# A change to a kernel

A Trainium2 kernel in raw Bass. Each change is traced through the code before it is run; then its result is given, and at the end why.

## The inputs

From the reference program:

~~~python
D_MODEL = 1024
BATCH = 1
SEQ = 512
DEPTH = 2
N_Q_HEADS = 8
N_KV_HEADS = 2
HEAD_DIM = 64
Q_GROUP = N_Q_HEADS // N_KV_HEADS
WINDOW = 128
BLOCK = 128
ROPE_THETA = 500000.0
ROT_DIM = HEAD_DIM // 4
ATTN_WIDTH = N_Q_HEADS * HEAD_DIM
KV_WIDTH = N_KV_HEADS * HEAD_DIM
NEG_INF = -1e30
CONV_WIDTH = D_MODEL // 2
CONV_K = 3
SSM_WIDTH = D_MODEL // 2
SSM_GROUP = 16
SSM_GROUPS = SSM_WIDTH // SSM_GROUP
SSM_STATE = 64
DT_MIN = 1e-3
DT_MAX = 1e-1
N_BRANCH = 3
GATE_WIDTH = N_BRANCH * D_MODEL
FFN_HIDDEN = -(-8 * D_MODEL // (3 * 256)) * 256
NORM_EPS = 1e-6
IN_SIZES = (ATTN_WIDTH, KV_WIDTH, KV_WIDTH, CONV_WIDTH, CONV_WIDTH, CONV_WIDTH, SSM_WIDTH, GATE_WIDTH)
IN_COLS = sum(IN_SIZES)
IN_SPLITS = tuple(int(v) for v in np.cumsum(IN_SIZES)[:-1])
DEPTH_2 = 1
V_DIM = 2 * HEAD_DIM
N_HEADS = D_MODEL // V_DIM
D_QK = 2 * N_HEADS * HEAD_DIM
D_V = N_HEADS * V_DIM
D_CONV = D_MODEL
CONV_WIDTH_2 = 31
D_FF = 4 * D_MODEL
N_BRANCH_2 = 2
N_MOD = 6
Q_BLOCK = 128
def setup_inputs(seed=0):
    out = dict(first_inputs(seed))
    for name, value in second_inputs(seed + 1).items():
        if name != "x":
            out[name + "_2"] = value
    return out
def setup_inputs(seed=0):
    import zlib
    import numpy as np
    out = dict(_drawn_inputs(seed))
    spreads = {}
    factors = {'ssm_a_re': 200.0,
     'lambda_q2_2': 8.0,
     'lambda_k2_2': 8.0,
     'b_gate': 4.754,
     'attn_sinks': 3.469,
     'ssm_a_im': 40.224,
     'ssm_b_re': 55.024,
     'ssm_b_im': 55.296,
     'ssm_c_re': 56.288,
     'ssm_c_im': 55.144,
     'ssm_log_dt': 44.096}
    for name, (base, spread) in spreads.items():
        noise = np.random.default_rng([zlib.crc32(name.encode()), seed]).standard_normal(out[name].shape)
        drawn = base * np.exp(spread * noise) if base else spread * noise
        out[name] = __import__('jax').numpy.asarray(drawn.astype(out[name].dtype))
    for name, factor in factors.items():
        out[name] = (out[name] * factor).astype(out[name].dtype)
    return out
~~~

## The kernel

This version passes the check below. Parts that the changes do not touch are left out, as marked.

~~~python
import concourse.bass as bass
from concourse import mybir
from contextlib import ExitStack, contextmanager
import itertools
import math
F32 = mybir.dt.float32
F32R = mybir.dt.float32r
ALU = mybir.AluOpType
ACT = mybir.ActivationFunctionType
AX = mybir.AxisListType
P = 128
T = 512
NB = T // P
D = 1024
KD = D // P
DEPTH = 2
EPS = 1e-6
UNIT = 1024
SLOTS = 4
AHEAD = SLOTS - 1
# ... lines 21 to 67 left out
    def done(self, ins):
        ins.then_inc(self.sem, 1)
        self.k += 1
        self.eng.wait_ge(self.sem, self.base + self.k)
@contextmanager
def rounds(eng, n, counts):
    start = {c: c.k for c in counts}
    with eng.Fori(0, n) as i:
# ... lines 76 to 78 left out
        for c, per in counts.items():
            assert c.k == per, (c.sem, c.k, per)
    for c, per in counts.items():
        c.base, c.k = 0, start[c] + n * per
def build(nc, d):
    with ExitStack() as top:
# ... lines 85 to 93 left out
        raw = sb(top, "raw", [P, SLOTS, UNIT])
        w_hi = sb(top, "w_hi", [P, SLOTS, UNIT], F32R)
        w_lo = sb(top, "w_lo", [P, SLOTS, UNIT], F32R)
# ... lines 97 to 106 left out
        (a_hi, a_hi_32), (a_lo, a_lo_32), (b_hi, b_hi_32), (b_lo, b_lo_32), (c_pair, c_pair_32) = (
            both_kinds(n) for n in ("a_hi", "a_lo", "b_hi", "b_lo", "c_pair"))
        mod_t = sb(top, "mod", [P, 48])
        mod = mod_t[:, :]
        ffn_gains = mod_t[:, 32:48]
        norm_gains = sb(top, "norm_gains", [P, 2, KD])
        ps = top.enter_context(nc.psum_tensor("ps", [P, 8, T], F32))
# ... lines 114 to 120 left out
        raw_in = [sem(f"raw_in{s}") for s in range(SLOTS)]
        hi_done = [sem(f"hi_done{s}") for s in range(SLOTS)]
        lo_done = [sem(f"lo_done{s}") for s in range(SLOTS)]
        used = [sem(f"used{s}") for s in range(SLOTS)]
        slot_sems = raw_in + hi_done + lo_done + used
# ... lines 126 to 147 left out
        def phase_end(*sets):
            for sems in sets:
                nums = sorted(s.num for s in sems)
                assert nums == list(range(nums[0], nums[-1] + 1))
                nc.sync.sem_clear(range(nums[0], nums[-1] + 1))
        before = [0]
        def place(u, turn0):
            return (before[0] + u) % SLOTS, turn0 + (before[0] + u) // SLOTS
        def load_unit(sp, u, src, turn0=0):
            s, turn = place(u, turn0)
            if not (isinstance(turn, int) and turn == 0):
                sp.wait_ge(lo_done[s], turn)
            k, n = src.shape[0] // P, src.shape[1]
            dst = raw[:, s, :].rearrange("p (k n) -> p k n", k=k)
            assert k * n == UNIT
            sp.dma_start(dst, src.rearrange("(k p) n -> p k n", p=P)).then_inc(raw_in[s], 16)
        def round_unit(act, u, turn0=0):
            s, turn = place(u, turn0)
            act.wait_ge(raw_in[s], 16 * (turn + 1))
            if not (isinstance(turn, int) and turn == 0):
                act.wait_ge(used[s], turn)
            act.activation(w_hi[:, s, :], raw[:, s, :], ACT.Copy).then_inc(hi_done[s], 1)
        def rest_unit(pool, u, turn0=0):
            s, turn = place(u, turn0)
            pool.wait_ge(hi_done[s], turn + 1)
            for at in (0, UNIT // 2):
                here = slice(at, at + UNIT // 2)
                ins = pool.tensor_tensor(w_lo[:, s, here], raw[:, s, here], w_hi[:, s, here].bitcast(F32), ALU.subtract)
            ins.then_inc(lo_done[s], 1)
        def multiply_unit(pe, u, outs, rhs, first, last, turn0=0, only=None, ready=None, between=None,
                          tile_done=None):
            s, turn = place(u, turn0)
            if not only:
                pe.wait_ge(lo_done[s], turn + 1)
# ... lines 182 to 199 left out
        def multiplied(eng, u, turn0=0):
            s, turn = place(u, turn0)
            eng.wait_ge(used[s], turn + 1)
# ... lines 203 to 205 left out
        def dve_add_squares(dve, steps, sq, before=0, turn=0):
            dve.wait_ge(squares, before + 1)
            for kt in range(1, KD):
                dve.wait_ge(squares, before + kt + 1)
                (steps if kt < KD - 1 else Count(dve, square_sum, turn)).done(
                    dve.tensor_tensor(sq[:, 0, :], sq[:, 0, :], sq[:, kt, :], ALU.add))
        def pe_sum(pe, sq, bank, sem_in=None, value=0, n_sq=1):
# ... lines 213 to 219 left out
        def dve_mean(dve, bank, turn, c_mean, width=NB, div=D):
            dve.wait_ge(sums_done, turn + 1)
            c_mean.done(dve.tensor_scalar(rstd[:, 0:width], ps[:, bank, 0:width], 1.0 / div, EPS, ALU.mult, ALU.add))
        def pool_rsqrt(pool, turn, width=NB):
            pool.wait_ge(mean_done, turn + 1)
            pool.tensor_tensor(rstd[:, 0:width], rstd[:, 0:width], neg_half[:, 0:width], ALU.pow).then_inc(rstd_done, 1)
        def pe_spread(pe, src, bank, sem_in, turn):
            pe.wait_ge(sem_in, turn + 1)
# ... lines 228 to 231 left out
        def act_rest(act, tiles, gain, h_hi, sq, ready):
            for kt in tiles:
                ready(kt)
                act.activation(h_hi[:, kt, :], x[:, kt, :], ACT.Identity, scale=gain[:, kt:kt + 1], bias=0.0)\
# ... lines 236 to 238 left out
        def dve_rest(dve, steps, tiles, gain, h_hi, h_lo, sq, total=0):
            for n, kt in enumerate(tiles):
                dve.wait_ge(h_hi_done, n + 1)
                dve.scalar_tensor_tensor(h_lo[:, kt, :], x[:, kt, :], gain[:, kt:kt + 1], h_hi[:, kt, :].bitcast(F32),
                                         ALU.mult, ALU.subtract).then_inc(h_lo_done, 1)
# ... lines 244 to 255 left out
        def act_next(act, tiles, gain, hi, sq, ready):
            for kt in tiles:
                ready(kt)
                act.activation(hi[:, kt, :], x[:, kt, :], ACT.Identity, scale=gain[:, kt:kt + 1], bias=0.0).then_inc(next_hi, 1)
                act.activation(sq[kt], x[:, kt, :], ACT.Square).then_inc(next_square, 1)
        def dve_next(dve, steps, tiles, gain, hi, lo, sq):
            for kt in tiles:
                dve.wait_ge(next_hi, kt + 1)
                steps.done(dve.scalar_tensor_tensor(lo[:, kt, :], x[:, kt, :], gain[:, kt:kt + 1],
                                                    hi[:, kt, :].bitcast(F32), ALU.mult, ALU.subtract))
# ... lines 266 to 279 left out
        def dve_normed_rest(dve, tiles, before, src, h_hi, h_lo):
            for kt in tiles:
                dve.wait_ge(h_hi_done, before + kt + 1)
                dve.tensor_tensor(h_lo[:, kt, :], src[:, kt, :], h_hi[:, kt, :].bitcast(F32), ALU.subtract)\
# ... lines 284 to 286 left out
        def pe_norm(pe, sq, turn=0):
            pe_sum(pe, sq, SUM_BANK, square_sum, turn + 1)
            pe_spread(pe, rstd, SPREAD_BANK, rstd_done, turn)
# ... lines 290 to 346 left out
        kdup = sem("kdup")
# ... lines 348 to 393 left out
        h_rounded = sem("h_rounded")
        h_made = sem("h_made")
# ... lines 396 to 414 left out
        ada_in = [sem(f"ada_in{k}") for k in range(2)]
        squared, mixed, m1_kept, s_made = lag_full, c_powers, b_powers, lags_done
        t_made, t_round, t_rest = bu_half, bu_full, ssm_x
# ... lines 418 to 423 stand in the diff
            parts, part_kept]
        in_ffn = [sem("ffn_" + n) for n in (
            'x_ready', 'row_kept', 'scaled', 'next_hi', 'next_square', 'dve_step', 'squares', 'square_sum',
# ... lines 427 to 442 left out
        def mixer1(l, loaded, rounded, following):
            rest = range(4, KD) if l else range(KD)
            gain = gains[:, KD * l:KD * l + KD]
            next_gain = gains[:, KD * (DEPTH + l):KD * (DEPTH + l) + KD]
            with ExitStack() as st:
# ... lines 448 to 461 left out
                bias = biases[:, l, :]
# ... lines 463 to 497 left out
                with nc.Block(no_gpsimd_drain=True) as block:
                    @block.sync
                    def _(sp):
# ... lines 501 to 534 left out
                        for n in range(SLOTS):
                            load_unit(sp, UNITS1 + n, following(n))
                    @block.gpsimd
                    def _(pool):
                        fractions_at = {START1[SINES_AT_0 + 1]: 0}
                        fractions_at.update({START1[gi] + AHEAD: ct for gi, ct in ANGLES_AT.items() if ct})
                        for un in range(UNITS1 + AHEAD):
                            if un == SLOTS:
                                pool_rsqrt(pool, 0)
                            if un in fractions_at:
                                pool.wait_ge(arg_done, fractions_at[un] + 1)
                                pool.tensor_tensor(arg, argr, arg, ALU.subtract).then_inc(frac_done, 1)
# ... lines 547 to 549 left out
                    def _(pe):
# ... lines 551 to 554 left out
                        def matrices(ct):
# ... lines 556 to 566 left out
                            for j in range(4):
                                r = slice(32 * j, 32 * j + 32)
# ... lines 569 to 574 left out
                        def inputs(ct):
# ... lines 576 to 578 left out
                            for half in range(2):
                                if half:
                                    pe.wait_ge(bu_half, ct + 1)
                                for part in range(2):
                                    for n in range(STEP):
                                        for j in (half, half + 2):
                                            r = slice(32 * j, 32 * j + 32)
# ... lines 586 to 603 left out
                        def scores(a):
# ... lines 605 to 608 left out
                            for hh in range(GROUP):
                                h = GROUP * g + hh
                                r = slice(64 * (h % 2), 64 * (h % 2) + 64)
# ... lines 612 to 626 left out
                        def values(a):
                            n, g = ITEMS[a]
                            pe.wait_ge(pt_done, a + 1)
                            for tile in range(2):
                                for b, half in itertools.product(range(0 if n else 1, 2), range(2)):
                                    hh = 2 * half + tile
                                    r = slice(64 * half, 64 * half + 64)
# ... lines 634 to 637 left out
                        for gi, (name, p) in enumerate(G1):
# ... lines 639 to 641 left out
                            if 0 <= a < 8:
                                if a == 0:
                                    pe.wait_ge(kdup, 32)
# ... lines 645 to 671 left out
                            for i in range(n_u):
                                def ready(k):
                                    if gi == 0 and 4 * i + k in rest:
                                        pe.wait_ge(h_lo_done, rest.index(4 * i + k) + 1)
                                    if gi == 2:
                                        pe.wait_ge(h_lo_done, len(rest) + 4 * i + k + 1)
# ... lines 678 to 724 left out
                    def _(act):
                        step = Count(act, act_step)
                        ahead = [rounded]
                        def prefetch(n):
                            while ahead[0] < min(n, UNITS1 + AHEAD):
                                round_unit(act, ahead[0])
                                ahead[0] += 1
                        def rounded_x(tiles):
                            for kt in tiles:
                                act.wait_ge(x_in[kt], 16)
                                act.activation(h_hi[:, kt, :], x[:, kt, :], ACT.Identity, scale=gain[:, kt:kt + 1], bias=0.0)\
# ... lines 736 to 761 left out
                        else:
                            act_rest(act, rest, gain, h_hi, ga, lambda kt: act.wait_ge(x_ready, rest.index(kt) + 1))
# ... lines 764 to 828 left out
                        act.wait_ge(h_lo_done, len(rest) + KD)
                        for gi, (name, p) in enumerate(G1):
# ... lines 831 to 849 left out
                            if gi == KV_AT + 4:
                                act.wait_ge(c7_free, 1)
                                act.dma_start(k[64:128, 0, :], k[0:64, 0, :]).then_inc(kdup, 16)
                                act.dma_start(k[0:64, 1, :], k[64:128, 1, :]).then_inc(kdup, 16)
# ... lines 854 to 875 left out
                            elif name in ("gc", "ga", "gs"):
# ... lines 877 to 887 left out
                                step.done(act.activation(dst[:, 0, :], src[:, 0, :], ACT.Tanh, scale=0.5,
                                                         bias=bias[:, b:b + 1]))
                                act.activation(dst[:, 1, :], src[:, 1, :], ACT.Tanh, scale=0.5,
                                               bias=bias[:, b + 1:b + 2]).then_inc(done, 1)
# ... lines 892 to 904 left out
                    def _(dve):
# ... lines 906 to 984 left out
                        def rests_x(tiles):
                            for kt in tiles:
                                dve.wait_ge(h_hi_done, kt + 1)
                                dve.scalar_tensor_tensor(h_lo[:, kt, :], x[:, kt, :], gain[:, kt:kt + 1],
                                                         h_hi[:, kt, :].bitcast(F32), ALU.mult, ALU.subtract).then_inc(h_lo_done, 1)
# ... lines 990 to 1018 left out
                        def scale_u(p):
                            emptied(dve, p)
                            both = u[:, 2 * p:2 * p + 2, :]
# ... lines 1022 to 1029 left out
                        dve.wait_ge(h_lo_done, len(rest) + KD)
# ... lines 1031 to 1235 left out
        def ffn1(l, loaded, rounded, following):
# ... lines 1237 to 1247 left out
            rest = range(6, KD)
# ... lines 1249 to 1251 left out
            h_hi, h_lo, sq = b_hi, b_lo, a_hi_32
            with ExitStack() as st:
# ... lines 1254 to 1264 left out
                with nc.Block(no_gpsimd_drain=True) as block:
                    @block.sync
                    def _(sp):
                        def load_up(c, u, turn0, i):
                            rows = slice(512 * (i % 2), 512 * (i % 2) + 512)
                            load_unit(sp, u, d["w_ffn_in"][l, rows, bass.ds(c * 256 + (FFN if i >= 2 else 0), 256)], turn0)
                        def load_down(c, u, turn0, i):
                            cols = slice(512 * i, 512 * i + 512)
# ... lines 1273 to 1310 left out
                        for n in range(SLOTS):
                            load_unit(sp, total + n, following(n))
                    @block.gpsimd
                    def _(pool):
                        for n in range(rounded, first_u):
                            if n == SLOTS:
# ... lines 1317 to 1321 left out
                        for n in range(last_u - per, total + AHEAD):
                            rest_unit(pool, n)
                    @block.tensor
                    def _(pe):
                        h = [(h_hi[:, i, :], h_lo[:, i, :]) for i in range(KD)]
                        def go_up(c, u, turn0, i):
# ... lines 1328 to 1331 left out
                            def ready(kt):
                                if isinstance(c, int) and c == 0 and i < 2 and 4 * k + kt in rest:
                                    pe.wait_ge(h_lo_done, rest.index(4 * k + kt) + 1)
                                if isinstance(c, int) and c == 1 and i < 2:
                                    pe.wait_ge(h_lo_done, len(rest) + 4 * k + kt + 1)
# ... lines 1337 to 1366 left out
                        for n in range(ups):
                            if n == ups - 1:
                                pe.wait_ge(down_free, 2 * (last - 1))
                                pe.wait_ge(ada_used, ADA_BLOCKS)
                                for b in range(ADA_BLOCKS // 2):
                                    g = slice(32 * (b % 4), 32 * (b % 4) + 32)
# ... lines 1373 to 1395 left out
                    def _(act):
                        act_rest(act, rest, gain, h_hi, sq, lambda kt: act.wait_ge(x_ready, rest.index(kt) + 1))
                        for n in range(rounded, SLOTS):
                            round_unit(act, n)
# ... lines 1400 to 1413 left out
                        def chunk(c, u, turn0, parity):
                            for n in range(per):
                                round_unit(act, u + n + ahead, turn0)
# ... lines 1417 to 1430 left out
                        round_unit(act, SLOTS)
                        multiplied(act, 2)
                        act_normed(act, range(0, 4), sq, h_hi)
                        round_unit(act, SLOTS + 1)
# ... lines 1435 to 1443 left out
                        for n in range(ups):
                            round_unit(act, last_u + n + ahead)
# ... lines 1446 to 1452 left out
                        for n in range(last_u + ups + ahead, total + 2):
                            round_unit(act, n)
# ... lines 1455 to 1458 left out
                        round_unit(act, total + 2)
# ... lines 1460 to 1462 left out
                    def _(dve):
# ... lines 1464 to 1466 left out
                        for kt in rest:
                            Count(dve, x_ready, rest.index(kt)).done(
                                tt(x[:, kt, :], x[:, kt, :], ps[:, LAST_MIX_BANK + kt - 6, :], ALU.add))
                        dve_rest(dve, step, rest, gain, h_hi, h_lo, sq, 4)
# ... lines 1471 to 1489 left out
                        def hidden_rest(c, parity):
                            dve.wait_ge(hid_hi_done, c + 1)
                            hl.done(tt(hid_lo[:, parity, :, :], act_in[:, :, :], hid_hi[:, parity, :, :].bitcast(F32),
                                       ALU.subtract))
# ... lines 1494 to 1518 left out
                        dve_normed_rest(dve, range(0, 4), len(rest), sq, h_hi, h_lo)
# ... lines 1520 to 1522 left out
                        dve_normed_rest(dve, range(4, KD), len(rest), sq, h_hi, h_lo)
# ... lines 1524 to 1539 left out
                        for at, n in ((0, 16), (16, 8)):
                            there = l * (2 * ADA_BLOCKS) + at
                            dst, b, src = mod[:, there:there + n], b_ada[:, at:at + n], ps[:, 6, at:at + n]
# ... lines 1543 to 1567 left out
        def ffn2(hid, act_in, sums_w, raw_d, spare):
# ... lines 1569 to 1575 left out
            sq, sums = c_pair_32, a_hi_32
            hf, t_hi, t_lo = c_pair_32, a_lo, c_pair
            one, two = sums_w[:, 0, :], sums_w[:, 1, :]
            m1, u2, u3, u5 = (spare[:, i // 2, i % 2, :].rearrange("p (q t) -> p q t", q=2) for i in range(4))
# ... lines 1580 to 1589 stand in the diff
                      M7: quarter(0, 1), M3: by_tile(two)}
            def squared_by(s):
                return 2 * s + 2
# ... lines 1593 to 1596 left out
                    per_down * mixes + p - tail
            def sync(sp):
                def load_pair(s, k):
# ... lines 1600 to 1606 stand in the diff
                    out, q = divmod(n % per_down, 2)
                    if s == mixes:
                        out = 1 - out
                    if n >= 2:
                        sp.wait_ge(lo_dve, n - 1)
# ... lines 1612 to 1625 stand in the diff
                    if r + 1 < mixes:
                        sp.wait_ge(lo_pool, products * r + lo_of[M2])
                        sp.wait_ge(s_made, 4 * r + 4)
                        load_pair(r + 2, 1)
                        sp.wait_ge(lo_pool, products * r + lo_of[M7])
                        load_pair(r + 2, 0)
# ... lines 1632 to 1643 left out
            def gpsimd(pool):
                for n in range(AHEAD, SLOTS):
                    rest_unit(pool, n)
                for r in range(mixes):
                    for j in (M1, M4, M2, M6, M5, M7, M3):
# ... lines 1649 to 1651 left out
                        for q in range(2):
                            at = slice(512 * q, 512 * q + 512)
                            ins = pool.tensor_tensor(by_tile(w_lo[:, s, at]), source[j][:, 4 * q:4 * q + 4, :],
                                                     by_tile(w_hi[:, s, at].bitcast(F32)), ALU.subtract)
# ... lines 1656 to 1661 left out
            def tensor(pe):
                half = [slice(0, 256), slice(256, 512)]
                low, high = range(4), range(4, 8)
                def of_h(tiles, t):
                    return [(b_hi[:, i, half[t]], b_lo[:, i, half[t]]) for i in tiles]
                def of_t(tiles, t):
                    return [(t_hi[:, i, half[t]], t_lo[:, i, half[t]]) for i in tiles]
# ... lines 1669 to 1684 left out
                def down(p, s, q, start, stop, first_bank=4, tile_done=None):
                    pe.wait_ge(lo_dve, down_number(p) + 1)
                    slot = w_slot(p)
# ... lines 1688 to 1690 left out
                    for o in range(4):
                        out = ps[:, first_bank + o, :].rearrange("p (h t) -> p h t", h=2)
                        for m in range(2):
                            at = m * 512 + o * P
                            wh, wl = w_hi[:, slot, at:at + P], w_lo[:, slot, at:at + P]
# ... lines 1696 to 1701 left out
                h = [(b_hi[:, i, :], b_lo[:, i, :]) for i in range(KD)]
                for u in range(SLOTS):
# ... lines 1704 to 1709 left out
                for r in range(mixes):
                    if r == 0:
                        pe.wait_ge(th_done, 1)
                    else:
                        pe.wait_ge(mixed, 7 * (r - 1) + C11)
# ... lines 1715 to 1721 stand in the diff
                    pe.wait_ge(m1_kept, r + 1)
                    product(r, M2)
                    pe.wait_ge(hid_lo_done, halves_by(r))
# ... lines 1725 to 1727 left out
                        pe.wait_ge(down_free, 2 * r)
                    down(pieces * r + D0A, r, 0, True, False)
                    down(pieces * r + D0B, r, 1, False, True)
# ... lines 1731 to 1736 stand in the diff
                    pe.wait_ge(down_free, 2 * r + 1)
                    down(pieces * r + D1A, r, 0, True, False)
                    pe.wait_ge(mixed, 7 * r + U5)
# ... lines 1740 to 1746 left out
                down(tail + 3, mixes, 1, False, True, first_bank=0, tile_done=down_tile)
                pe.wait_ge(square_sum, 1)
                pe.wait_ge(squares, KD)
# ... lines 1750 to 1756 stand in the diff
                        p = pieces_rounded[0]
                        r, j = divmod(p, pieces)
                        s = w_slot(p)
                        if p < SLOTS:
                            multiplied(act, p)
                        else:
                            act.wait_ge(piece_used, p - SLOTS + 1)
                        if p >= tail or j in (D0A, D0B, D1A, D1B):
                            n_down = down_number(p)
                            act.wait_ge(d_in[n_down % 2], 16 * (n_down // 2 + 1))
                            act.activation(w_hi[:, s, :], raw_d[:, n_down % 2, :], ACT.Copy).then_inc(piece_hi, 1)
                        else:
                            if j in (M1, M7):
                                act.wait_ge(pair_in[0], 32 * (r + 1))
                            if j in (M4, M2):
                                act.wait_ge(pair_in[1], 32 * (r + 1))
                            needs = {M5: 1, M6: 2, M7: 3, M3: 4}
                            if j in needs:
                                act.wait_ge(s_made, 4 * r + needs[j])
                            act.activation(by_tile(w_hi[:, s, :]), source[j], ACT.Copy).then_inc(piece_hi, 1)
                        pieces_rounded[0] += 1
# ... lines 1778 to 1785 stand in the diff
                    for m, banks_of in ((0, slice(0, 4, 3)), (1, slice(1, 3))):
                        act.activation(act_in[:, banks_of, q, :], ps[:, 4 * q + m, :].rearrange("p (h t) -> p h t", h=2),
                                       ACT.Relu).then_inc(th_done, 1)
                first_relu(0)
                round_to(3)
                first_relu(1)
                act.wait_ge(squared, squared_by(0))
                hid_round(0, slice(0, 4))
                round_to(4)
                for r in range(mixes):
                    act.wait_ge(piece_used, pieces * r + 1)
                    act.activation(m1, ps[:, 0, :].rearrange("p (q t) -> p q t", q=2), ACT.Copy).then_inc(m1_kept, 1)
                    round_to(pieces * r + 12)
                    act.wait_ge(squared, squared_by(r + 1) - 1)
                    hid_round(r + 1, slice(0, 3))
                    round_to(min(pieces * r + 14, tail + 2))
                    act.wait_ge(squared, squared_by(r + 1))
                    hid_round(r + 1, slice(3, 4))
                    round_to(pieces * r + 15)
                round_to(total)
                for n, kt in enumerate(late):
# ... lines 1807 to 1811 left out
                    act.activation(sums[:, kt, :], sums[:, kt, :], ACT.Identity, scale=scale[:, 8 + kt:9 + kt], bias=0.0)\
                        .then_inc(out_scaled, 1)
            def vector(dve):
# ... lines 1815 to 1818 left out
                made, rest, sm = Count(dve, t_made), Count(dve, t_rest), Count(dve, s_made)
# ... lines 1820 to 1824 left out
                def hid_rest(s, banks_of, n):
                    dve.wait_ge(hid_hi_done, n)
                    hl.done(tt(hid[:, 1, s % 2, banks_of, :, :], act_in[:, banks_of, :, :],
                               hid[:, 0, s % 2, banks_of, :, :].bitcast(F32), ALU.subtract))
                def rest_down(p):
                    dve.wait_ge(piece_hi, p + 1)
                    s = w_slot(p)
                    ld.done(tt(w_lo[:, s, :], raw_d[:, down_number(p) % 2, :], w_hi[:, s, :].bitcast(F32), ALU.subtract))
# ... lines 1833 to 1839 left out
                def sums_123(r):
                    dve.wait_ge(pair_in[0], 32 * (r + 1))
                    dve.wait_ge(pair_in[1], 32 * (r + 1))
                    if r:
                        dve.wait_ge(lo_pool, products * r)
# ... lines 1845 to 1853 stand in the diff
                made.done(tt(b22, b22, b11, ALU.subtract))
                made.done(tt(b21, b21, b22, ALU.subtract))
# ... lines 1856 to 1866 stand in the diff
                    if r:
                        hid_rest(r, slice(3, 4), halves_by(r))
                        add_down(pieces * (r - 1) + D1B, 1, first=r == 1)
# ... lines 1870 to 1873 left out
                    sm.done(tt(by_tile(two), quarter(1, 0), by_tile(two), ALU.subtract))
# ... lines 1875 to 1889 left out
                    hid_rest(r + 1, slice(0, 3), 2 * r + 2)
# ... lines 1891 to 1893 left out
                hid_rest(mixes, slice(3, 4), halves_by(mixes))
# ... lines 1895 to 1931 left out
        UNITS2 = 2 * len(G2)
# ... lines 1933 to 1957 left out
        def mixer2(st, loaded, rounded, following):
            h_hi, h_lo = a_hi, a_lo
            q, k, gc = b_hi_32, b_lo_32, c_pair_32
# ... lines 1961 to 1989 left out
            scaled_in = [ps[:, 5, :], ps[:, 7, :]]
# ... lines 1991 to 2006 left out
            def sync(sp):
# ... lines 2008 to 2028 left out
                for n in range(SLOTS):
                    load_unit(sp, UNITS2 + n, following(n))
            def gpsimd(pool):
                pool_steps, roped = Count(pool, pool_step), Count(pool, rope_done)
                summed = Count(pool, tap_summed)
                for un in range(UNITS2 + AHEAD):
                    if un == 0:
                        pool.wait_ge(mean_done, 1)
                        for cols, done in ((slice(NB, 2 * NB), rstd_done), (slice(0, NB), first_root)):
# ... lines 2038 to 2060 left out
                    if un in (2 * CV3 + 2, 2 * CV3 + 4):
                        r = (un - 2 * CV3 - 2) // 2
                        these = slice(16 * r, 16 * r + 16)
# ... lines 2064 to 2086 left out
            def tensor(pe):
# ... lines 2088 to 2094 left out
                def scores(i):
# ... lines 2096 to 2101 left out
                    for c in range(2):
                        r = slice(64 * c, 64 * c + 64)
# ... lines 2104 to 2125 left out
                def slot(i):
# ... lines 2127 to 2132 left out
                def sum_parts(src, tiles, bank):
                    for n, kt in enumerate(tiles):
                        g = slice(32 * (n % 4), 32 * (n % 4) + 32)
# ... lines 2136 to 2183 left out
                for gi, (name, p) in enumerate(G2):
# ... lines 2185 to 2187 left out
                    for half in range(HALVES):
# ... lines 2189 to 2208 left out
                        for s in STEPS_AT.get((gi, half), []):
                            slot(s)
# ... lines 2211 to 2262 left out
            def scalar(act):
                step = Count(act, act_step)
                ahead = [rounded]
                def prefetch(n):
                    while ahead[0] < min(n, UNITS2 + AHEAD):
                        round_unit(act, ahead[0])
                        ahead[0] += 1
                prefetch(SLOTS)
                for kt in range(KD):
                    act.wait_ge(normed, kt + 1)
                    act.activation(h_hi[:, kt, :], sq[:, kt, :], ACT.Identity, bias=mod[:, kt:kt + 1])\
# ... lines 2274 to 2277 left out
                def exps(i):
# ... lines 2279 to 2283 left out
                    for c in range(2):
                        ed.done(act.activation(pr[:, i % 2, c, 0:w], ps[:, 4 + c, 0:w], ACT.Exp,
                                               bias=stat[i % 2][:, 2 + c:3 + c],
# ... lines 2287 to 2305 left out
                for gi, (name, p) in enumerate(G2):
                    two = slice(2 * p, 2 * p + 2)
                    done = acc_free[gi % 2]
                    def slot(i):
# ... lines 2310 to 2319 left out
                    if 0 <= tap_half < 2 * KD:
# ... lines 2321 to 2325 left out
                        for m in range(3):
# ... lines 2327 to 2329 left out
                            bias = pcol("conv_b", kt) if j == 0 else 0.0
                            act.activation(tap_prod[m], src, ACT.Identity, scale=w, bias=bias).then_inc(tap_made, 1)
# ... lines 2332 to 2335 left out
                    for half in range(HALVES):
# ... lines 2337 to 2342 left out
                        for s in STEPS_AT.get((gi, half), []):
                            slot(s)
                        if half % 2 == 0:
                            prefetch(2 * gi + 1 + half // 2 + AHEAD)
# ... lines 2347 to 2358 left out
                    if name == "wo" and p == 3:
                        act.wait_ge(xy_done, 7)
                        act.activation(conv[:, 6, :], src[:, 0, :], ACT.Square).then_inc(squares, 1)
                        step.done(act.activation(att[:, 6, :], src[:, 0, :], ACT.Identity, scale=gain_post[:, 6:7], bias=0.0))
# ... lines 2363 to 2385 left out
                    elif name == "wo" and p == 3:
                        act.wait_ge(xy_done, 8)
                        act.activation(conv[:, 7, :], src[:, 1, :], ACT.Square).then_inc(squares, 1)
                        act.activation(att[:, 7, :], src[:, 1, :], ACT.Identity, scale=gain_post[:, 7:8], bias=0.0)\
                            .then_inc(done, 1)
                    elif name == "wo":
# ... lines 2392 to 2394 left out
                        for o in range(2):
                            t = 2 * p + o
                            ins = act.activation(att[:, t, :], src[:, o, :], ACT.Identity, scale=gain_post[:, t:t + 1],
                                                 bias=0.0)
# ... lines 2399 to 2412 left out
                                ins.then_inc(vt_done, 1)
                    if gi == CV3:
                        for kt in range(4, KD):
# ... lines 2416 to 2427 stand in the diff
                step.done(dve.tensor_reduce(pick, ident[:, 0:P:32], AX.X, ALU.add))
                step.done(ts(pick, pick, 1.0 / D, None, ALU.mult))
                step.done(stt(gain1, mod[:, 8:16], 1.0, norm_gains[:, 1, :], ALU.add, ALU.mult))
# ... lines 2431 to 2439 left out
                for kt in range(KD + 1):
# ... lines 2441 to 2443 left out
                    if kt:
                        dve.wait_ge(h_hi_done, kt)
                        stt(h_lo[:, kt - 1, :], sq[:, kt - 1, :], mod[:, kt - 1:kt], h_hi[:, kt - 1, :].bitcast(F32),
                            ALU.add, ALU.subtract).then_inc(h_lo_done, 1)
# ... lines 2448 to 2453 left out
                step.done(tt(gain_post, mod[:, 16:24], pcol("post_norm1", 0, 8), ALU.mult))
                step.done(stt(ffn_gains[:, 0:8], mod[:, 32:40], 1.0, pcol("pre_norm2", 0, 8), ALU.add, ALU.mult))
                step.done(tt(ffn_gains[:, 8:16], mod[:, 40:48], pcol("post_norm2", 0, 8), ALU.mult))
                step.done(ts(head_gain, pcol("head_norm"), 1.0 - LAM_INIT, None, ALU.mult))
                dve.wait_ge(par_act, 1)
                step.done(tt(neg_lam, lam_t[:, 3:4], lam_t[:, 2:3], ALU.subtract))
                step.done(ts(neg_lam, neg_lam, LAM_INIT, None, ALU.subtract))
# ... lines 2461 to 2509 left out
                def prod_rest(kt, src):
                    n_prod[0] += 1
                    dve.wait_ge(prod_hi, n_prod[0])
                    pl.done(stt(h_lo[:, kt, :], src, 0.5, h_hi[:, kt, :].bitcast(F32), ALU.mult, ALU.subtract))
# ... lines 2514 to 2517 left out
                def head_means(r, bank):
                    these = slice(16 * r, 16 * r + 16)
# ... lines 2520 to 2528 left out
                def head_roots(r):
                    these = slice(16 * r, 16 * r + 16)
# ... lines 2531 to 2551 left out
                for gi, (name, p) in enumerate(G2):
                    two = slice(2 * p, 2 * p + 2)
# ... lines 2554 to 2556 left out
                    if gi == LN_AT:
                        dve.wait_ge(spread, 2)
                        for kt in range(KD):
                            ct.done(tt(conv[:, kt, :], conv[:, kt, :], ps[:, SPREAD_BANK, :], ALU.subtract))
# ... lines 2561 to 2656 left out
                cm.done(ts(second, part, 0.0, EPS, ALU.max, ALU.add))
                ys, hs, hm = Count(dve, y_scaled), Count(dve, h_scaled), Count(dve, h_made)
                def shifted(kt):
# ... lines 2660 to 2665 stand in the diff
                    dve.wait_ge(h_rounded, kt + 1)
                    hm.done(stt(b_lo[:, kt, :], scaled_in[kt % 2], mod[:, 24 + kt:25 + kt], b_hi[:, kt, :].bitcast(F32),
                                ALU.add, ALU.subtract))
# ... lines 2669 to 2684 left out
        for l in range(DEPTH):
            stage[0] = f"{l}_"
            mixer1(l, SLOTS, AHEAD if l else 0, lambda n: first_of_ffn1(l, n))
# ... lines 2688 to 2692 left out
            ffn1(l, SLOTS, AHEAD, (lambda n: first_of_mixer1(l + 1, n)) if l + 1 < DEPTH else first_of_mixer2)
# ... lines 2694 to 2709 left out
        with ExitStack() as st:
            mixer, room = mixer2(st, SLOTS, AHEAD, first_of_ffn2)
            ffn = ffn2(*room)
            units_m, units_f = before[0], before[0] + UNITS2
# ... lines 2714 to 2806 left out
        np.broadcast_to(lambdas, (P, 256))], axis=1)
# ... lines 2808 to 2831 left out
~~~

## The check

Each version is built for the chip and then run in the instruction-level simulator with its race detector on. The run must end, and the outputs must be finite and agree with the reference within bounds. A version can fail by a data race, a semaphore race, a deadlock, NaN or inf, wrong values, a read of memory that it has not written, or a refusal by the build. The simulator fills memory that was never written with NaN and refuses most reads of bytes that still belong to an earlier tile.

## Change 1, to the kernel above

~~~diff
--- before.py
+++ after.py
@@ -418,6 +418,7 @@
         piece_hi, piece_used, lo_pool, lo_dve = ssm_y, ssm_y_free, arg_done, frac_done
         pair_in = [trig_done, turns_done]
         d_in = [gelu_in, gelu_th]
+        h_kept = kdup
         in_mixer = [
             x_ready, row_kept, scaled, next_hi, next_square, dve_step, squares, square_sum, sums_done,
             mean_done, rstd_done, spread, normed, h_hi_done, h_lo_done, x_done, x_done_odd, pair_scaled,
@@ -1580,10 +1581,12 @@
             C11, U2, U5, U3, C22, C21, C12 = range(1, 8)
             scale = ffn_gains
             late = (4, 5, 6, 7, 0, 1, 2, 3)
+            pair_slot = [place(2 * k, 0)[0] for k in range(2)]
+            assert sorted(pair_slot) == [0, 2]
             def by_tile(t):
                 return t.rearrange("p (t c) -> p t c", c=P)
             def quarter(k, m):
-                return raw[:, 2 * k:2 * k + 2, :].rearrange("p q (t m c) -> p (q t) m c", m=2, c=P)[:, :, m, :]
+                return raw[:, pair_slot[k]:pair_slot[k] + 2, :].rearrange("p q (t m c) -> p (q t) m c", m=2, c=P)[:, :, m, :]
             def w_slot(p):
                 return (before[0] + p) % SLOTS
             source = {M1: quarter(0, 0), M4: quarter(1, 1), M2: quarter(1, 0), M6: by_tile(two), M5: by_tile(one),
@@ -1600,7 +1603,7 @@
                     for q in range(2):
                         cols = 512 * s + 256 * q
                         src = d["w_ff12"][512 * k:512 * k + 512, cols:cols + 256]
-                        sp.dma_start(raw[:, 2 * k + q, :].rearrange("p (t c) -> p t c", c=256),
+                        sp.dma_start(raw[:, pair_slot[k] + q, :].rearrange("p (t c) -> p t c", c=256),
                                      src.rearrange("(t p) c -> p t c", p=P)).then_inc(pair_in[k], 16)
                 def load_down(n):
                     s = n // per_down
@@ -1612,14 +1615,14 @@
                     src = d["w_ff22"][512 * s + 256 * q:512 * s + 256 * q + 256, 512 * out:512 * out + 512]
                     sp.dma_start(raw_d[:, n % 2, :].rearrange("p (t c) -> p t c", c=512),
                                  src.rearrange("(t p) c -> p t c", p=P)).then_inc(d_in[n % 2], 16)
+                for k in range(2):
+                    for u in (2 * k, 2 * k + 1):
+                        slot, turn = place(u, 0)
+                        sp.wait_ge(lo_done[slot], turn + 1)
+                    load_pair(1, k)
                 sp.wait_ge(h_made, KD)
                 for n in range(2):
                     load_down(n)
-                for u in range(SLOTS):
-                    slot, turn = place(u, 0)
-                    sp.wait_ge(lo_done[slot], turn + 1)
-                for k in range(2):
-                    load_pair(1, k)
                 for r in range(mixes):
                     for n in (2, 3):
                         load_down(per_down * r + n)
@@ -1715,7 +1718,7 @@
                     product(r, M1)
                     if r == 0:
                         pe.wait_ge(th_done, 2)
-                        pe.wait_ge(t_rest, 2)
+                        pe.wait_ge(t_rest, 1)
                     else:
                         pe.wait_ge(mixed, 7 * (r - 1) + C21)
                     product(r, M4)
@@ -1731,6 +1734,8 @@
                     product(r, M6)
                     if r:
                         pe.wait_ge(mixed, 7 * (r - 1) + C12)
+                    else:
+                        pe.wait_ge(t_rest, 2)
                     product(r, M5)
                     pe.wait_ge(mixed, 7 * r + U2)
                     product(r, M7)
@@ -1750,7 +1755,6 @@
                 pe_sum(pe, sq[:, 3:5, :], SUM_BANK, n_sq=2)
                 pe_spread(pe, rstd, SPREAD_BANK, rstd_done, 0)
             def scalar(act):
-                round_unit(act, SLOTS - 1)
                 pieces_rounded = [0]
                 def round_to(n):
                     while pieces_rounded[0] < min(n, total):
@@ -1778,8 +1782,9 @@
                 def hid_round(s, banks_of):
                     act.activation(hid[:, 0, s % 2, banks_of, :, :], act_in[:, banks_of, :, :], ACT.Copy)\
                         .then_inc(hid_hi_done, 1)
+                round_to(1)
                 act.wait_ge(t_made, 4)
-                for k in range(2):
+                for k in (1, 0):
                     act.activation(t_hi[:, 4 * k:4 * k + 4, :], hf[:, 4 * k:4 * k + 4, :], ACT.Copy).then_inc(t_round, 1)
                 def first_relu(q):
                     multiplied(act, 2 * q + 1)
@@ -1845,9 +1850,7 @@
                     sm.done(tt(by_tile(one), quarter(0, 1), quarter(1, 1), ALU.add))
                     sm.done(tt(by_tile(two), by_tile(one), quarter(0, 0), ALU.subtract))
                     sm.done(tt(quarter(0, 1), quarter(0, 0), quarter(0, 1), ALU.subtract))
-                for k in range(2):
-                    both = slice(4 * k, 4 * k + 4)
-                    step.done(tt(hf[:, both, :], b_hi[:, both, :].bitcast(F32), b_lo[:, both, :].bitcast(F32), ALU.add))
+                dve.wait_ge(h_kept, KD)
                 b11, b12, b21, b22 = hf[:, 0:4, 0:256], hf[:, 0:4, 256:512], hf[:, 4:8, 0:256], hf[:, 4:8, 256:512]
                 made.done(tt(b11, b12, b11, ALU.subtract))
                 made.done(tt(b12, b22, b12, ALU.subtract))
@@ -1856,11 +1859,13 @@
                 def first_squares(q):
                     dve.wait_ge(th_done, 2 * q + 2)
                     squares_of(act_in[:, :, q, :])
+                def t_remainder(n, k):
+                    both = slice(4 * k, 4 * k + 4)
+                    dve.wait_ge(t_round, n)
+                    rest.done(tt(t_lo[:, both, :], hf[:, both, :], t_hi[:, both, :].bitcast(F32), ALU.subtract))
+                t_remainder(1, 1)
                 first_squares(0)
-                for k in range(2):
-                    both = slice(4 * k, 4 * k + 4)
-                    dve.wait_ge(t_round, k + 1)
-                    rest.done(tt(t_lo[:, both, :], hf[:, both, :], t_hi[:, both, :].bitcast(F32), ALU.subtract))
+                t_remainder(2, 0)
                 first_squares(1)
                 hid_rest(0, slice(0, 4), 1)
                 for r in range(mixes):
@@ -2416,12 +2421,15 @@
                             prod_round(h_hi[:, kt, :], gc[:, kt, :], 0.5)
                 act.wait_ge(parts, 5)
                 act.activation(kept, ps[:, SUM_BANK, :], ACT.Copy).then_inc(part_kept, 1)
+                round_unit(act, UNITS2 + AHEAD)
                 act.wait_ge(y_scaled, 3)
                 act.activation(first_row, ps[:, FIRST_ROW, :], ACT.Copy).then_inc(row_copied, 1)
                 for kt in range(KD):
                     act.wait_ge(h_scaled, kt + 1)
                     act.activation(b_hi[:, kt, :], scaled_in[kt % 2], ACT.Identity, bias=mod[:, 24 + kt:25 + kt])\
                         .then_inc(h_rounded, 1)
+                    act.activation(c_pair_32[:, kt, :], scaled_in[kt % 2], ACT.Identity, bias=mod[:, 24 + kt:25 + kt])\
+                        .then_inc(h_kept, 1)
             def vector(dve):
                 step = Count(dve, dve_step)
                 tt, ts, stt = dve.tensor_tensor, dve.tensor_scalar, dve.scalar_tensor_tensor
@@ -2660,6 +2668,8 @@
                     ys.done(tt(x[:, kt, :], x[:, kt, :], ps[:, FIRST_ROW, :], ALU.mult))
                 def renormed(kt):
                     dve.wait_ge(x_renewed, kt + 1)
+                    if kt >= 2:
+                        dve.wait_ge(h_kept, kt - 1)
                     hs.done(stt(scaled_in[kt % 2], x[:, kt, :], ffn_gains[:, kt:kt + 1], ps[:, SECOND_ROW, :],
                                 ALU.mult, ALU.mult))
                 def rest_made(kt):
~~~

### Trace

1. Hunks in order.
 - `h_kept = kdup` gives a mixer1 semaphore a second name.
 - ffn2: `pair_slot` replaces fixed `raw` slots in `quarter` and `load_pair`.
 - sync: `load_pair(1, k)` moves ahead of `sp.wait_ge(h_made, KD)`, with lo_done waits per pair.
 - PE: `t_rest` 2 becomes 1 before M4, and 2 before M5 in round 0.
 - scalar: `round_unit(act, SLOTS - 1)` leaves ffn2; `round_to(1)` is added; the `t_hi` order is (1, 0).
 - vector: the two adds that built `hf` go, replaced by `h_kept >= 8`; `t_remainder` runs high half first.
 - mixer2 scalar: `round_unit(act, UNITS2 + AHEAD)` is added, as is a second activation of `scaled_in[kt % 2]` (PSUM bank 5 or 7) into `c_pair_32`.
 - mixer2 vector: `renormed` waits `h_kept >= kt - 1` from kt = 2.

2. Does `kdup` start at zero? Mixer1 raises it to 32 with two DMAs, and `pe.wait_ge(kdup, 32)` is used in both layers. Without a clear between the layers, layer 1's wait would already be met by layer 0's count. The set that holds it is left out, so a clear after layer 1 cannot be shown. Assuming the same phase end follows both layers, the value is 0 in mixer2 and reaches 8. The survival of `h_made` from mixer2 into `sp.wait_ge(h_made, KD)` indicates that no clear of such counts separates mixer2 from ffn2.

3. `pair_slot` is computed when `ffn2(*room)` is called, and `units_m, units_f = before[0], before[0] + UNITS2` comes after that. So it uses mixer2's base, while the sync function's `place` runs later. Can these differ? Only if UNITS2 mod 4 is 2. UNITS2 = 2·len(G2). `wo` has p up to 3, so four groups to a 1024-wide matrix; the second block's widths D_QK, D_V and D_CONV are all 1024. A list of four-group matrices gives len(G2) a multiple of 4, and UNITS2 a multiple of 8. G2 itself is left out, but on those widths the bases agree mod 4. The assertion needs an even base. The base is two passes of the same UNITS1 plus ffn1 total, hence even.

4. Early `load_pair(1, k)`: the waits cover units 2k and 2k+1, whose slots are `pair_slot[k]` and `pair_slot[k] + 1`. Each lo_done follows Pool's subtraction, which itself waited on hi_done, so both readers of that raw slot are finished. Nothing there needs h_made: `raw` is not one of the h buffers. `load_down` still waits for h_made before touching `raw_d`. Could it stall? Unit 3 needs ACT's rounding, now issued before h is made, then Pool's `rest_unit(pool, n)`. The chain moves forward only.

5. `round_unit(act, UNITS2 + AHEAD)`: AHEAD = 3, so it is ffn2's unit 3, the removed call's unit under another base. It waits `raw_in`, which sync supplies in `load_unit(sp, UNITS2 + n, following(n))`, and `used` of mixer2's last unit. It stands after `act.wait_ge(parts, 5)`, when the wo products are in hand. No cycle is visible.

6. `round_to(1)`: piece 0 is M1, waiting `multiplied(act, 0)` and `pair_in[0] >= 32`. PE's unit 0 needs only h and its weights, not t_hi, so ACT does not wait on itself. The loads now precede h_made, so 32 can arrive.

7. Which halves do M4 and M5 need? The DVE lines make b11 := b12−b11, b12 := b22−b12, b22 := b22−b11, b21 := b21−b22. Tiles 4..7 hold b21 and b22, used by M4 and M6; tiles 0..3 hold the operands of M5 and M7. With k = 1 rounded first, t_round 1 and t_rest 1 both mean the high half. M4 and M6 are covered, and M5 waits 2 before the low half is read. `t_lo` lies over `hf`, but each half is written only after its own ACT copy, and the halves are disjoint.

8. Who writes `hf` now? ACT, with `c_pair_32[:, kt, :]`, 8 tiles, each incrementing h_kept; `dve.wait_ge(h_kept, KD)` precedes the first difference. The value is scaled_in + bias, equal to the old hi + lo up to rounding. `gc` held c_pair before. ACT's own product reads raise `prod_hi`, for which DVE's `prod_rest` waits; DVE's `pl.done` reads wait for themselves before `renormed`, and ACT waits for `h_scaled` before it writes. Later uses of c_pair in the omitted lines are not visible.

9. Overwrite of `scaled_in`: `renormed(2)` writes bank 5 after h_kept >= 1, so tile 0 has been copied. `renormed(7)` waits 6, tile 5 copied. The write-after-read is closed.

10. Now the neighbours of the added activation. For kt = 0, ACT reads bank 5 into b_hi and increments h_rounded to 1. ACT then reads bank 5 again at once for c_pair_32. On DVE, `rest_made(0)` waits only `h_rounded >= 1` and then reads `scaled_in[0]`, also bank 5, all 128 partitions. Does a line order the two? `rest_made` has no wait on h_kept, and ACT's second read waits on nothing of DVE's. Before the change ACT was finished with the bank when h_rounded fired. Now both engines are released by the same event onto one bank and every quadrant.

11. Is a read against a read harmful? The Trainium skill's PSUM page says any two different engines among TensorE, ScalarE and VectorE on one bank × quadrant at once raise PSUM_COLLISION, ScalarE read with VectorE read included, and readers get wrong data. `renormed`'s wait cannot help for kt = 0, since it names only kt >= 2 and guards the overwrite. If the omitted order puts `renormed(kt + 2)` before `rest_made(kt)`, bank 5 would already be overwritten, so `rest_made(kt)` must come first. A middle tile, kt = 3, meets the same pair on bank 7; for kt = 7 no later `renormed` exists. Nearby passing code holds ACT's read of FIRST_ROW back with `act.wait_ge(y_scaled, 3)`, although the row is readable earlier. That is consistent with keeping the two engines apart, though another reason may exist.

12. Weighing. Strassen halves, slots, early loads and the overwrite close. The `kdup` clear and the omitted c_pair uses are residual. The unclosed item is the unordered ACT and DVE access of banks 5 and 7 after h_rounded, first possible at tile 0. Both are reads, so the values stay right if the check ignores read pairs; this is the main uncertainty. The forecast is a PSUM bank conflict reported as a data race.

Verdict before the run: it fails with a data race (chance of passing: 42 in 100).

### Result

The version failed with a data race.

~~~text
PsumBankConflict: PSUM bank conflict (core 0): DVE READ(ps) and the earlier Activation READ(ps) both use PSUM bank 5, partitions 0-31, and nothing orders them: the earlier instruction is Activation instruction #1073 and engine DVE is only synchronized with Activation instructions through #1072.
Prior Instruction I-19362 : ACT Activation out=[dt.float32@sb_c_pair_32_set:[[4096, 128], [1, 512]]] in=[dt.float32@ps_set+2560:[[4096, 128], [1, 512]], dt.float32@sb_mod_set+24:[[48, 128], [1, 1]], 1, 0] func=ActivationFunctionType.Identity  update:S[kdup]++1
Current Instruction I-21063 : DVE TensorScalarPtr wait:S[h_rounded]>=1 out=[dt.float32r@sb_b_lo_set:[[4096, 128], [1, 512]]] in=[dt.float32@ps_set+2560:[[4096, 128], [1, 512]], dt.float32@sb_mod_set+24:[[48, 128], [1, 1]], dt.float32@sb_b_hi_set:[[4096, 128], [1, 512]]] op0=AluOpType.add reverse0=False op1=AluOpType.subtract reverse1=False apply_transpose=False is_tensor_scalar_addr=False is_scalar_tensor_tensor=True is_tensor_tensor_scan=False negate_second_output=False  update:S[h_made]++1
~~~

## Trying a fix

Step 10 found it: DVE's read of bank 5 in `rest_made(0)` waits `h_rounded`, covering Activation #1072, while #1073 (I-19362) reads that bank into `c_pair_32`. Every `rest_made(kt)` must also wait for `h_kept` at kt + 1, which cures banks 5 and 7 alike.

~~~diff
--- before.py
+++ after.py
@@ -2675,4 +2675,5 @@
                 def rest_made(kt):
                     dve.wait_ge(h_rounded, kt + 1)
+                    dve.wait_ge(h_kept, kt + 1)
                     hm.done(stt(b_lo[:, kt, :], scaled_in[kt % 2], mod[:, 24 + kt:25 + kt], b_hi[:, kt, :].bitcast(F32),
                                 ALU.add, ALU.subtract))
~~~

With the added wait, DVE reads each bank only after both ACT reads of it, and `h_made` then carries that order on to its waiters. ACT's second copy depends on nothing in `rest_made(kt)`, so no cycle arises. The remaining risks are the left-out clear of `kdup` and left-out readers of `c_pair`, which the bank conflict may have hidden. A pass is the likelier outcome. Chance of passing: 74 in 100.

The patched version passed the check.

The run confirms that `h_kept` at kt + 1 orders DVE's read after ACT's second read; the patched version was not run on a chip. The patch cures the fault, keeps the whole change, and takes away the overlap of ACT's second read with `rest_made(kt)`. Placing the `c_pair_32` activation before the one that raises `h_rounded` would by the code be another mend (not run).

## Why change 1 failed

The deciding rule is in the Trainium skill's PSUM page: two engines may not access one bank × quadrant at once, reads included. Before the change, ACT read a `scaled_in` bank once for each tile after `h_scaled`, and the end of that read raised `h_rounded`, so DVE's existing wait covered all of it. By that page a chip would raise `PSUM_COLLISION` and mostly return wrong data if the reads overlap, which is likely because the end of ACT's first read releases DVE while ACT's second read comes next in its queue with no wait (not run).

The trace in hindsight. The forecast was right, and step 10 decided it; step 11 supplied the read-against-read rule. The result settles the main doubt in step 12, whether the check counts read pairs: it does. The even base in step 3 is settled too, since `assert sorted(pair_slot) == [0, 2]` did not stop the build. Steps 2, 3, 6 and 7 rested partly on left-out lines (the set holding `kdup`, `G2`, `product`), and the halves that M4, M5, M6 and M7 use were inferred. The patched version keeps `kdup` as `h_kept` and passed, which supports the zero start assumed in step 2: a left-over 32 would have met the new waits early. The second copy into `c_pair_32`, the early loads and the half order also remain there and passed together.

To carry over. When a change adds a second read of a PSUM bank on one engine after the instruction that signals another engine, check that something orders the new read before or after the other engine's access to that bank; unordered reads of one bank and quadrant by two engines conflict.
